# A change to a kernel

A Trainium2 kernel in Tile. Each change is traced through the code before it is run; then its result is given, and at the end why.

## The inputs

From the reference program:

~~~python
D_MODEL = 2048
BATCH = 1
SEQ = 256
DEPTH = 2
CHUNK = 64
N_META = 16
D_FF = 4 * D_MODEL
MIX_WIDTH = D_MODEL
POOL_WIDTH = MIX_WIDTH // 2
POOL_WINDOWS = (2, 4, 8, 16)
POOL_GROUP = POOL_WIDTH // len(POOL_WINDOWS)
SSM_WIDTH = MIX_WIDTH - POOL_WIDTH
SSM_GROUP_CH = 16
SSM_GROUPS = SSM_WIDTH // SSM_GROUP_CH
SSM_STATE = 64
DT_MIN = 0.001
DT_MAX = 0.1
HEAD_DIM = 128
N_HEADS = D_MODEL // HEAD_DIM
N_KV_HEADS = 4
KV_GROUP = N_HEADS // N_KV_HEADS
IDX_HEADS = 16
IDX_DIM = 64
ROPE_THETA = 500000.0
ROPE_FRAC = 4
TOPK_MAX = 256
Q_BLOCK = 128
EPS = 1e-6
N_EVEN = (DEPTH + 1) // 2
N_ODD = DEPTH // 2
Q_W = N_HEADS * HEAD_DIM
KV_W = N_KV_HEADS * HEAD_DIM
IQ_W = IDX_HEADS * IDX_DIM
C_IN_WIDTH = Q_W + 2 * KV_W + IQ_W + IDX_DIM + IDX_HEADS
kernel_name = 'hybrid_pool_s5_dsa_block'
_drawn_inputs = setup_inputs
def setup_inputs(seed: int = 0) -> dict:
    key = jax.random.key(seed)
    ks = jax.random.split(key, 24)
    f32 = jnp.float32
    def nrm(k, shape, s):
        return jax.random.normal(k, shape, f32) * s
    n_idx = jnp.arange(SSM_STATE, dtype=f32)
    return {
        'x': nrm(ks[0], (BATCH, SEQ, D_MODEL), 1.0),
        'meta': nrm(ks[1], (N_META, D_MODEL), 1.0),
        'norm_g': 1.0 + nrm(ks[2], (DEPTH, 4, D_MODEL), 0.02),
        'ab_w_in': nrm(ks[3], (N_EVEN, D_MODEL, MIX_WIDTH), D_MODEL ** -0.5),
        'pool_w': nrm(ks[4], (N_EVEN, len(POOL_WINDOWS), POOL_GROUP, POOL_GROUP), POOL_GROUP ** -0.5),
        'pool_scale': 1.0 + nrm(ks[5], (N_EVEN, POOL_WIDTH), 0.02),
        's5_lambda_re': -0.5 + nrm(ks[6], (N_EVEN, SSM_GROUPS, SSM_STATE), 0.01),
        's5_lambda_im': math.pi * n_idx + nrm(ks[7], (N_EVEN, SSM_GROUPS, SSM_STATE), 0.01),
        's5_log_dt': jax.random.uniform(ks[8], (N_EVEN, SSM_GROUPS), f32, math.log(DT_MIN), math.log(DT_MAX)),
        's5_b_re': nrm(ks[9], (N_EVEN, SSM_GROUPS, SSM_STATE, SSM_GROUP_CH), (2.0 * SSM_GROUP_CH) ** -0.5),
        's5_b_im': nrm(ks[10], (N_EVEN, SSM_GROUPS, SSM_STATE, SSM_GROUP_CH), (2.0 * SSM_GROUP_CH) ** -0.5),
        's5_c_re': nrm(ks[11], (N_EVEN, SSM_GROUPS, SSM_GROUP_CH, SSM_STATE), (2.0 * SSM_STATE) ** -0.5),
        's5_c_im': nrm(ks[12], (N_EVEN, SSM_GROUPS, SSM_GROUP_CH, SSM_STATE), (2.0 * SSM_STATE) ** -0.5),
        's5_d': nrm(ks[13], (N_EVEN, SSM_GROUPS, SSM_GROUP_CH), 1.0),
        's5_w_glu': nrm(ks[14], (N_EVEN, SSM_WIDTH, SSM_WIDTH), SSM_WIDTH ** -0.5),
        'ab_w_out': nrm(ks[15], (N_EVEN, MIX_WIDTH, D_MODEL), MIX_WIDTH ** -0.5),
        'c_w_in': nrm(ks[16], (N_ODD, D_MODEL, C_IN_WIDTH), D_MODEL ** -0.5),
        'c_w_out': nrm(ks[17], (N_ODD, Q_W, D_MODEL), Q_W ** -0.5),
        'mlp_w1': nrm(ks[18], (DEPTH, D_MODEL, D_FF), D_MODEL ** -0.5),
        'mlp_w2': nrm(ks[19], (DEPTH, D_FF, D_MODEL), D_FF ** -0.5),
    }
def setup_inputs(seed=0):
    import zlib
    import numpy as np
    out = dict(_drawn_inputs(seed))
    spreads = {}
    factors = {}
    for name, (base, spread) in spreads.items():
        noise = np.random.default_rng([zlib.crc32(name.encode()), seed]).standard_normal(out[name].shape)
        drawn = base * np.exp(spread * noise) if base else spread * noise
        out[name] = __import__('jax').numpy.asarray(drawn.astype(out[name].dtype))
    for name, factor in factors.items():
        out[name] = (out[name] * factor).astype(out[name].dtype)
    return out
~~~

## The kernel

This version passes the check below. Parts that the changes do not touch are left out, as marked.

~~~python
import math
from contextlib import ExitStack, nullcontext
import numpy as np
import concourse.bass as bass
import concourse.tile as tile
from concourse import mybir
F32 = mybir.dt.float32
F32R = mybir.dt.float32r
I32 = mybir.dt.int32
AF = mybir.ActivationFunctionType
ALU = mybir.AluOpType
AX = mybir.AxisListType.X
MULT, ADD, SUB, MAX = ALU.mult, ALU.add, ALU.subtract, ALU.max
T = 272
D = 2048
META = 16
CHUNK = 64
EPS = 1e-6
NCH = 16
WINDOWS = (2, 4, 8, 16)
L = 8
NK = T // L
NUNIT = 8
TOPK = 64
NH = 16
HD = 128
NEG = -3.0e38
MASKED = 1.0e30
MAGIC = 12582912.0
N_HALF = 684
def f32split(x, bits):
    m, e = math.frexp(x)
    return math.ldexp(math.floor(m * 2 ** bits) / 2 ** bits, e)
class Stream:
    def __init__(self, nc, tc, wall, raw, wp):
        self.nc, self.tc, self.wall, self.raw, self.wp, self.hold = nc, tc, wall, raw, wp, None
        self.plan = []
        self.last = None
        self.marks = []
    def slots(self, pool, bufs, first=True):
        x, y = [(pool, bufs)] * bufs, [(self.wp, 4)] * 4
        self.pools, self.start = x + y if first else y + x, len(self.plan)
    def mark(self, label):
        self.marks.append((label, self.last.ins.name))
    def next(self, what, size=1024, whole=False):
        nc, i = self.nc, len(self.plan)
        self.plan.append(what)
        src = self.raw.tile([128, 1024], F32, name="wraw")
        n = 256 if i == 0 else 1024
        for o in range(0, 1024, n):
            nc.sync.dma_start(out=src[:, o:o + n], in_=self.wall[i][:, o:o + n])
        if whole:
            return src
        if self.hold and i >= self.hold[0]:
            with self.tc.issue_after(self.hold[1]), self.tc.issue_after(self.hold[2]):
                return self.parts(i, src, size)
        return self.parts(i, src, size)
    def parts(self, i, src, size):
        nc = self.nc
        hl, bufs = self.pools[(i - self.start) % len(self.pools)]
        hi = hl.tile([128, 1024], F32R, name="whi", bufs=bufs)
        lo = hl.tile([128, 1024], F32R, name="wlo", bufs=bufs)
        n = 256 if i == 0 else size
        for o in range(0, size, n):
            x = slice(o, o + n)
            nc.scalar.activation(out=hi[:, x], in_=src[:, x], func=AF.Copy)
            nc.vector.tensor_tensor(out=lo[:, x], in0=src[:, x], in1=hi[:, x].bitcast(F32), op=SUB)
        return hi, lo
def build(ctx, nc, tc, A, out, dbg=None, stop=None):
    vec, act, pe, sp, pool = nc.vector, nc.scalar, nc.tensor, nc.sync, nc.gpsimd
    sq = nc.gpsimd
    dbg = dbg or (lambda name, ap: None)
    keep = ctx.enter_context(tc.tile_pool(name="keep", bufs=1))
    resid = ctx.enter_context(tc.tile_pool(name="resid", bufs=2))
    apool = ctx.enter_context(tc.tile_pool(name="apool", bufs=4))
    wr = ctx.enter_context(tc.tile_pool(name="wr", bufs=4))
    small = ctx.enter_context(tc.tile_pool(name="small", bufs=3))
    tmp = ctx.enter_context(tc.tile_pool(name="tmp", bufs=4))
    mm = ctx.enter_context(tc.tile_pool(name="mm", bufs=2, space=bass.MemoryType.PSUM))
    sd = ctx.enter_context(tc.tile_pool(name="sd", bufs=4, space=bass.MemoryType.PSUM))
    dram = ctx.enter_context(tc.tile_pool(name="dram", bufs=1, space=bass.MemoryType.DRAM))
    wp = ctx.enter_context(tc.tile_pool(name="wp", bufs=4))
    st = Stream(nc, tc, A["wall"], wr, wp)
    ones = keep.tile([128, 128], F32, name="ones")
    vec.memset(ones, 1.0)
    eps = keep.tile([128, 1], F32, name="eps")
    vec.memset(eps, EPS)
    act.activation(out=eps, in_=eps, func=AF.Copy)
    g_t = keep.tile([128, 2, 4, NCH], F32, name="g_t")
    act.dma_start(out=g_t, in_=A["gT"])
    h = [resid.tile([128, 8, T], F32, name="h") for _ in range(2)]
    def load_h(c, n=4, queue=sp):
        queue.dma_start(out=h[c // 8][:, c % 8:c % 8 + n, :], in_=A["hT"][:, c:c + n, :])
# ... lines 94 to 96 left out
    ident = keep.tile([128, 128], F32, name="ident")
    spare = keep.tile([128, 1], F32, name="spare")
    vec.memset(spare, 1.0)
    def hx(c, t0=0):
        return h[c // 8][:, c % 8, t0:]
    def hx2(c, k, t0=0):
        return h[c // 8][:, c % 8:c % 8 + k, t0:]
    def pt2():
        return mm.tile([128, 2, 512], F32, name="mm")
    def ps1():
        return sd.tile([128, 512], F32, name="sd")
    def busy(o, k, after=None):
        with tc.high_priority(600):
            for _ in range(k):
                with tc.issue_after(after) if after else nullcontext():
                    after = pe.matmul(out=o[:, 384:512], lhsT=ones, rhs=ones, start=True, stop=True, skip_group_check=True).ins
    class Pair:
        def __init__(self, wide):
            self.t = [pt2()] if wide else [ps1(), ps1()]
        def m(self, i):
            return self.t[0][:, i, :] if len(self.t) == 1 else self.t[i]
        def spans(self, n, o=0):
            if len(self.t) == 1:
                return [(0, 2, self.t[0][:, :, o:o + n])]
            return [(i, 1, x[:, None, o:o + n]) for i, x in enumerate(self.t)]
    def tt(out, in0, in1, op):
        return vec.tensor_tensor(out=out, in0=in0, in1=in1, op=op)
    def soon():
        return tc.high_priority(600)
    def stt(out, in0, scalar, in1, op0, op1):
        return vec.scalar_tensor_tensor(out=out, in0=in0, scalar=scalar, in1=in1, op0=op0, op1=op1)
    def tsc(out, in0, s1, s2, op0, op1=None):
        if op1 is None:
            vec.tensor_scalar(out=out, in0=in0, scalar1=s1, scalar2=None, op0=op0)
        else:
            vec.tensor_scalar(out=out, in0=in0, scalar1=s1, scalar2=s2, op0=op0, op1=op1)
    def copy(out, in_, scale=1.0):
        return act.activation(out=out, in_=in_, func=AF.Copy, scale=scale)
    def split(hi, lo, src):
        copy(hi, src)
        tt(lo, src, hi.bitcast(F32), SUB)
    def three(o, wh, wl, ah, al, first, last):
        pe.matmul(out=o, lhsT=wh, rhs=ah, start=first, stop=False)
        pe.matmul(out=o, lhsT=wh, rhs=al, start=False, stop=False)
        st.last = pe.matmul(out=o, lhsT=wl, rhs=ah, start=False, stop=last)
    def two(o, wh, wl, both, ah, first, last):
        pe.matmul(out=o, lhsT=wh, rhs=both, start=first, stop=False, skip_group_check=True)
        st.last = pe.matmul(out=o[:, :256], lhsT=wl, rhs=ah, start=False, stop=last, skip_group_check=True)
    def linear(name, groups, kcs, actf, n, row0=0, col0=0, before=None, mid=None, m_outer=False,
               wide=None):
        pts = [Pair(i < 2 and not m_outer) for i in range(len(groups))]
        nq = len(kcs) // 4
        def product(pt, w, q, i, m):
            s = slice(i * 256 + m * 128, i * 256 + m * 128 + 128)
            c, ends = kcs[4 * q + i], (q == 0 and i == 0, q == nq - 1 and i == 3)
            if wide:
                two(pt.m(m), w[0][:, s], w[1][:, s], wide(c), actf(c)[0], *ends)
            else:
                three(pt.m(m)[:, :n], w[0][:, s], w[1][:, s], *actf(c), *ends)
        for q in range(nq):
            if before:
                before(q)
            for pt, g in zip(pts, groups):
                w = st.next((name, row0 + q * 512, 4, col0 + g * 256, 256))
                if mid and pt is pts[0]:
                    mid(q)
                for i, m in [(i, m) for m in range(2) for i in range(4)] if m_outer and q == nq - 1 else \
                        [(i, m) for i in range(4) for m in range(2)]:
                    product(pt, w, q, i, m)
        return pts
    class Sums:
        def __init__(self, n, late=2):
            self.n, self.late, self.squares = n, late, []
            self.acc = small.tile([128, T], F32, name="sqacc", bufs=2)
        def add(self, c, src):
            n = self.n
            if c == 0:
                act.activation(out=self.acc[:, :n], in_=src, func=AF.Square)
                return
            sq = tmp.tile([128, T], F32, name="sq", tag="t1", bufs=4)
            act.activation(out=sq[:, :n], in_=src, func=AF.Square)
            if c < NCH - self.late:
                tt(self.acc[:, :n], self.acc[:, :n], sq[:, :n], ADD)
            else:
                self.squares.append(sq)
        def totals(self, w, t0=0, runs=4, ps=None):
            ps = ps or ps1()
            parts = [self.acc] + self.squares
            for j, x in enumerate(parts):
                for i in range(runs):
                    self.end = pe.matmul(out=ps[:w, i:i + 1], lhsT=x[:, t0 + i * w:t0 + i * w + w], rhs=ones[:, 0:1],
                                         start=j == 0 and i == 0, stop=j == len(parts) - 1, skip_group_check=True)
            return ps
    def rstd_from(ps, w, n=4):
        v, s, r, t = (small.tile([128, 4], F32, name=x)[:w, :n] for x in ("nv", "ns", "nr", "nt"))
        act.activation(out=s, in_=ps[:w, :n], func=AF.Sqrt, bias=eps[:w], scale=1.0 / D)
        tsc(v, ps[:w, :n], 1.0 / D, EPS, MULT, ADD)
        vec.reciprocal(out=v, in_=v)
        tt(r, s, v, MULT)
        stt(t, s, -0.5, r, MULT, MULT)
        stt(r, t, 1.5, r, ADD, MULT)
        return r
    def root_table(last):
        with tc.issue_after(last.ins):
            act.activation(out=spare, in_=spare, func=AF.Sqrt)
    def bcast(r, w, ps=None):
        ps = ps or ps1()
        dg = tmp.tile([128, T], F32, name="dg", tag="t1", bufs=4)[:w, :4 * w]
        tt(dg.rearrange("p (i q) -> p i q", i=4), ident[:w, None, :w].to_broadcast([w, 4, w]),
           r[:, :, None].to_broadcast([w, 4, w]), MULT)
        bcast.last = pe.matmul(out=ps[:, :4 * w], lhsT=ones[:w, :], rhs=dg, start=True, stop=True, skip_group_check=True)
        return ps[:, :4 * w]
    def keep_bcast(r, w, ps=None):
        o = small.tile([128, T], F32, name="rb", bufs=2)
        copy(o[:, :4 * w], bcast(r, w, ps))
        return o
    def act_tiles():
        hi = [apool.tile([128, 8, T], F32R, name="a") for _ in range(2)]
        lo = [apool.tile([128, 8, T], F32R, name="a") for _ in range(2)]
        return hi, lo
    def side_by_side():
        x = [apool.tile([128, 8, T], F32R, name="a").rearrange("p (c s) t -> p c s t", s=2) for _ in range(4)]
        return [[y[:, :, s, :] for y in x] for s in range(2)] + [x]
    def chunk(hl, s, c, t0=0, n=None):
        k = 16 // len(hl[s])
        return hl[s][c // k][:, c % k, t0:t0 + (n or T - t0)]
    def acts(hl, t0=0, n=None):
        return lambda c: (chunk(hl, 0, c, t0, n), chunk(hl, 1, c, t0, n))
    def normed_split(layer, i, c, hl, t0=0):
        hi, lo = chunk(hl, 0, c, t0), chunk(hl, 1, c, t0)
        g = g_t[:, layer, i, c:c + 1]
        x = copy(hi, hx(c, t0), scale=g)
        stt(lo, hx(c, t0), g, hi.bitcast(F32), MULT, SUB)
        return x
    def residual(layer, i, mix, sums, t0, after):
        n = T - t0
        bt = ps1()
        ps = sums.totals(n // 4)
# ... lines 235 to 239 left out
        kept = small.tile([128, T], F32, name="rb", bufs=2)[:, :n]
        d = []
        def quarter(q):
            for c in (0, 1, 2) if q == 0 else (4 * q, 4 * q + 2):
# ... lines 244 to 247 left out
                t = tmp.tile([128, 2, T], F32, name="rt", tag="t2", bufs=4)[:, :k, :n]
# ... lines 249 to 256 left out
    def mlp(layer, a, t0, hpool, quarter):
        n = T - t0
        aget = acts(a, t0, n)
        wide = (lambda c: a[2][c // 4][:, c % 4, :, t0:]) if len(a) == 3 else None
        r = []
        sums = Sums(n, 0)
        facc = [resid.tile([128, 8, T], F32, name="acc") for _ in range(2)]
        def fx(c, k):
            return facc[c // 8][:, c % 8:c % 8 + k, :n]
        osums = Sums(n)
        w1, w2 = f"w1_{layer}", f"w2_{layer}"
        def squares(q):
            quarter(q)
            for c in range(max(0, 4 * q - 4), 4 * q):
                sums.add(c, hx(c, t0))
        def last_squares(q):
            if q == 3:
                for c in range(12, 16):
                    sums.add(c, hx(c, t0))
        def taken(g, pt, force=False):
            o = {}
            for (m, k, x), (_, _, y) in zip(pt.spans(n), pt.spans(n, 256 if wide else 0)):
                if force or wide:
                    o[g, m] = tmp.tile([128, 2, T], F32, name="rl", tag="t2", bufs=4)[:, :k, :n]
                    copy(o[g, m], y if wide else x)
                    if wide:
                        tt(o[g, m], o[g, m], x, ADD)
            return o
        def out1(g, pt, raws, fh, fl):
            raws = raws or taken(g, pt)
            for m, k, x in pt.spans(n):
                c = 2 * g + m
                rb = r[0][:, None, :n].to_broadcast([128, k, n])
                rl = raws[g, m] if raws else tmp.tile([128, 2, T], F32, name="rl", tag="t2", bufs=4)[:, :k, :n]
                stt(rl, rl if raws else x, 0.0, rb, MAX, MULT)
                act.activation(out=rl, in_=rl, func=AF.Square)
                split(fh[c // 8][:, c % 8:c % 8 + k, :n], fl[c // 8][:, c % 8:c % 8 + k, :n], rl)
        for b in range(4):
            fh = [hpool.tile([128, 8, T], F32R, name="f") for _ in range(2)]
            fl = [hpool.tile([128, 8, T], F32R, name="f") for _ in range(2)]
# ... lines 297 to 305 left out
                def spread(q):
                    if q == 2:
                        with tc.high_priority(250), tc.issue_after(st.last.ins):
                            r.append(keep_bcast(root, n // 4, ps))
                        for g, pt in zip(gs, pts):
                            out1(g, pt, raws, fh, fl)
# ... lines 312 to 337 left out
        return fx, osums
    def by_tokens(get, pts, name, row, col, qs, t_outer=False):
        ws = [st.next((name, row + 256 * q, 2, col, 512)) for q in qs]
        order = [(j, i, t) for j in range(len(qs)) for i in range(2) for t in range(2)]
        for j, i, t in sorted(order, key=lambda x: x[2]) if t_outer else order:
            (hi, lo), c = ws[j], 2 * qs[j] + i
            ah, al = get(c)
            s, w = slice(128 * t, 128 * t + 128), slice(512 * i, 512 * i + 512)
            three(pts[t], ah[:, s], al[:, s], hi[:, w], lo[:, w], c == 0, c == NCH - 1)
    def tail(b, fget, facc):
        f = [x.rearrange("p c t -> p (c t)")[:, :D] for x in facc]
        if b == 3:
            ht = [apool.tile([128, 8, T], F32, name="a").rearrange("p c t -> p (c t)")[:, :D] for _ in range(2)]
            gb = apool.tile([128, 8, T], F32, name="a").rearrange("p c t -> p (c t)")[:, :D]
# ... lines 352 to 358 left out
        ss = small.tile([128, 2, 4], F32, name="ss", bufs=1)
        for g in range(4):
# ... lines 361 to 368 left out
            for t in range(2):
# ... lines 370 to 374 left out
                if b == 3:
                    sq = tmp.tile([128, 2 * T], F32, name="sq", tag="t2", bufs=4)[:, :512]
                    act.activation(out=sq, in_=x, func=AF.Square, accum_out=ss[:, t, g:g + 1])
                    fg = tmp.tile([128, 2 * T], F32, name="fg", tag="t2", bufs=4)[:, :512] if end else x
# ... lines 379 to 387 left out
    def mixer0(mx):
        a = act_tiles()
        aget = acts(a)
        kd = dram.tile([NUNIT, 128, 15 * 16], F32, name="kd")
        qd = dram.tile([NUNIT, 128, 1024], F32, name="qd")
        lam = mx.tile([128, 3, 32], F32, name="lam")
        Uf = mx.tile([128, 64 * NK + 32], F32, name="U")
        Sf = mx.tile([128, 64 * NK + 32], F32, name="S")
        U, S = (x[:, :64 * NK].rearrange("p (x k) -> p x k", k=NK) for x in (Uf, Sf))
        for x in (Uf, Sf):
            pool.memset(x[:, 64 * NK:], 0.0)
        un = resid.tile([128, 8, T], F32, name="acc")
        w = T // 4
        tags = {"q": 2, "w": 1, "p": 2, "m1": 2, "qq": 2, "ut": 2}
        same = {"qq": "m1", "qr": "q", "yt": "ut", "pwa": "q", "pwb": "w"}
        def st_tile(name):
            tag = same.get(name, name)
            return mx.tile([128, 4 * T if tag == "p" else 1024], F32, name=name, tag=tag, bufs=tags[tag])[:, :1024]
        sums0 = Sums(T, 0)
        def squares(q):
            for c in range(4 * q, 4 * q + 4):
                sums0.add(c, hx(c))
        def prepare(q):
            if q == 0:
                act.dma_start(out=lam, in_=A["lam"])
                sq.dma_start(out=ident, in_=A["ident"])
            for c in range(4 * q, 4 * q + 4):
                normed_split(0, 0, c, a)
            if q:
                squares(q - 1)
        def ahead(q):
            if q < 3:
                load_h(4 * q + 4)
        def u_out(gs, pts):
            for g, pt in zip(gs, pts):
                for m, k, x in pt.spans(T):
                    tt(un[:, 2 * g + m:2 * g + m + k, :], x, rb[:, None, :].to_broadcast([128, k, T]), MULT)
# ... lines 425 to 444 left out
        pw = ssm_powers(mx, lam, st_tile)
        tz = []
        def toeplitz():
            p = len(tz)
            t = resid.tile([128, 8 * T], F32, name="tz", tag="h")[:, :2048].rearrange("p (u g x) -> p u g x", u=2, g=8)
            src = kd[2 * p:2 * p + 2].rearrange("u (g c) x -> c (u g) x", c=16)
            for j in range(L):
                sq.dma_start(out=t[16 * j:16 * j + 16].rearrange("p u g x -> p (u g) x"),
                             in_=src[:, :, 112 - 16 * j:240 - 16 * j])
            tz.append(t)
        work = ssm_tables(mx, pw, st_tile, u_in, U, S, kd, qd, toeplitz)
        count = [0]
        def fill(q):
            if count[0] % 3 == 0:
                next(work)
            count[0] += 1
        for g in (3,):
            u_out([g], linear("ab_in", [g], range(16), aget, T, col0=1024, before=fill))
        st.mark("in_ssm")
        up = resid.tile([128, 8, T], F32, name="acc")
        rc = mx.tile([128, 4, 16], F32, name="rc")
        sq.dma_start(out=rc, in_=A["rcount"])
        psc = mx.tile([128, 8], F32, name="psc")
        sq.dma_start(out=psc, in_=A["pscale"])
        def difference(g, win):
            u = up[:, 2 * g:2 * g + 2, :]
            cur, sh = u, 1
            while sh < win:
                nxt = tmp.tile([128, 2, T], F32, name="win", tag="t2", bufs=4)
                copy(nxt[:, :, :sh], cur[:, :, :sh])
                tt(nxt[:, :, sh:], cur[:, :, sh:], cur[:, :, :T - sh], ADD)
                cur, sh = nxt, sh * 2
            tt(cur[:, :, :16], cur[:, :, :16], rc[:, g:g + 1, :].to_broadcast([128, 2, 16]), MULT)
            stt(u[:, :, 16:], cur[:, :, 16:], 1.0 / win, u[:, :, 16:], MULT, SUB)
            tt(u[:, :, :16], cur[:, :, :16], u[:, :, :16], SUB)
        for g, win in enumerate(WINDOWS):
            pt, = linear("ab_in", [g], range(16), aget, T, before=fill)
            tt(up[:, 2 * g:2 * g + 2, :], pt.t[0][:, :, :T], rb[:, None, :].to_broadcast([128, 2, T]), MULT)
            difference(g, win)
        st.mark("in_pool")
        yp = [apool.tile([128, 8, T], F32R, name="a") for _ in range(2)]
        for g in range(4):
            if g % 2 == 0:
                wp = st.next(("pool", g * 256, 4, 0, 256), whole=True)
            pt = pt2()
            for k in range(2):
                for m in range(2):
                    o = (g % 2) * 512 + k * 256 + m * 128
                    st.last = pe.matmul(out=pt[:, m, :T], lhsT=wp[:, o:o + 128], rhs=up[:, 2 * g + k, :],
                                        start=k == 0, stop=k == 1)
            for m in range(2):
                c = 2 * g + m
                copy(yp[0][:, c, :], pt[:, m, :T], scale=psc[:, c:c + 1])
                stt(yp[1][:, c, :], pt[:, m, :T], psc[:, c:c + 1], yp[0][:, c, :].bitcast(F32), MULT, SUB)
        dbg("yp_hi", yp[0].bitcast(F32))
        st.mark("pool_w")
        g2 = [mx.tile([128, 4 * T], F32, name=f"g2{i}", tag="p", bufs=2).rearrange("p (c t) -> p c t", c=4) for i in range(2)]
        gl = [apool.tile([128, 8, T], F32R, name="a") for _ in range(2)]
        mix = [resid.tile([128, 8, T], F32, name="acc") for _ in range(2)]
        yget = lambda c: (yp[0][:, c, :], yp[1][:, c, :])
        def rest():
            for _ in work:
                yield
            yield from y_out(mx, pw, st_tile, Uf, Sf, S, toeplitz, tz, qd, gl, g2, turned)
        turned = []
        outs = rest()
        for g in range(8):
            pt, = linear("ab_out", [g], range(8), yget, T, before=lambda q: next(outs, None))
            copy(mix[g // 4][:, (2 * g) % 8:(2 * g) % 8 + 2, :], pt.t[0][:, :, :T])
        for _ in outs:
            pass
        st.mark("out1")
        ys = [apool.tile([128, 8, T], F32R, name="a") for _ in range(2)]
        gget = lambda c: (gl[0][:, c, :], gl[1][:, c, :])
        for gs in ([0, 1, 2], [3]):
            with tc.issue_after(turned[0]):
                pts = linear("glu", gs, range(8), gget, T)
            for g, pt in zip(gs, pts):
                for m, k, x in pt.spans(T):
                    c = slice(2 * g + m, 2 * g + m + k)
                    w2 = tmp.tile([128, 2, T], F32, name="rl", tag="t2", bufs=4)[:, :k]
# ... lines 526 to 533 left out
        h[:] = [resid.tile([128, 8, T], F32, name="h") for _ in range(2)]
        for q in range(4):
            load_h(4 * q)
        sums = Sums(T)
# ... lines 538 to 547 left out
    def ssm_powers(mx, lam, st_tile):
        space = [st_tile("pwa"), st_tile("pwb")]
        n = [0]
        def t(dt=F32, w=32):
            if (n[0] % 1024) + w > 1024:
                n[0] += 1024 - n[0] % 1024
            x = space[n[0] // 1024][:, n[0] % 1024:n[0] % 1024 + w]
            n[0] += w
            return x.bitcast(dt) if dt != F32 else x
# ... lines 557 to 608 left out
        def floor_half(o, x):
            tsc(o, x, 0.5, -0.25, MULT, ADD)
            tsc(o, o, MAGIC, None, ADD)
            tsc(o, o, MAGIC, None, SUB)
# ... lines 613 to 639 left out
        vec.reciprocal(out=den, in_=den)
# ... lines 641 to 648 left out
        f1 = mx.tile([128, 32, 2], F32, name="f1")
        f2 = mx.tile([128, 32, 2], F32, name="f2")
# ... lines 651 to 673 left out
        ard = mx.tile([128, 32, 2, 9], F32, name="ard")
        aix = mx.tile([128, 32, 2, 9], F32, name="aix")
        for i in range(2):
            vec.tensor_copy(ard[:, :, i, :], pr)
        vec.tensor_copy(aix[:, :, 0, :], pi)
        tsc(aix[:, :, 1, :], pi, -1.0, None, MULT)
        return f1, f2, ard, aix
    def ssm_tables(mx, pw, st_tile, u_in, U, S, kd, qd, toeplitz):
        f1, f2, ard, aix = pw
        kp = [mx.tile([128, 15 * 16], F32, name=f"kp{i}") for i in range(2)]
        xb = [mx.tile([128, 8, 2, 16], F32, name=f"xb{i}") for i in range(2)]
        for i in range(2):
            pool.memset(kp[i][:, :112], 0.0)
            pool.memset(xb[i], 0.0)
        sh = [128, 8, 8, 16]
        dk = mx.tile([128, NUNIT, 16], F32, name="dk")
        sq.dma_start(out=dk, in_=A["dk"])
        vec.memset(S[:, :, 0], 0.0)
        def first(i):
            bc = mx.tile([128, 528], F32, name="bc", tag="bc", bufs=2)[:, :512].rearrange("p (x a c) -> p x a c", x=4, a=8)
# ... lines 694 to 697 left out
            x1 = mx.tile([128, 8, 16], F32, name="x1", bufs=2)
            x2 = mx.tile([128, 8, 16], F32, name="x2", bufs=2)
# ... lines 700 to 726 left out
            return x1, x2, ad, ax
        def second(i, x1, x2, ad, ax):
            p, w = st_tile("p"), st_tile("w")
            p4, w4 = (x.rearrange("p (a j c) -> p a j c", a=8, j=8) for x in (p, w))
# ... lines 731 to 734 left out
                m1 = st_tile("m1")
# ... lines 736 to 750 left out
        for i in range(NUNIT):
# ... lines 752 to 755 left out
            if i in (3, 5):
                toeplitz()
            yield
    def y_out(mx, pw, st_tile, Uf, Sf, S, toeplitz, tz, qd, gl, g2, turned):
        a8, x8 = pw[2][:, :, :, 8], pw[3][:, :, :, 8]
        qs = {}
        def load(i):
            qs[i] = st_tile("qr" if i % 2 else "qq")
            sq.dma_start(out=qs[i], in_=qd[i])
        def sums_of(p):
            yt = st_tile("yt")
            pc = [ps1(), ps1()]
            def at(u, g):
                return pc[g % 2][64 * u:64 * u + 64, 128 * (g // 2):128 * (g // 2) + 128]
            for g in range(8):
                for u in range(2):
                    x = NK * (16 * p + 8 * u + g)
                    pe.matmul(out=at(u, g), lhsT=Uf[:, x:x + 64], rhs=tz[p][:, u, g, :],
                              start=g < 2, stop=False, skip_group_check=True)
            for a in range(4):
                for r in range(2):
                    for g in range(2):
                        for u in range(2):
                            half = slice(64 * g, 64 * g + 64)
                            x = NK * (16 * p + 8 * u + 2 * a + r)
                            last = pe.matmul(out=at(u, 2 * a + g), lhsT=Sf[half, x:x + 64],
                                             rhs=qs[2 * p + u][half, 256 * a + 128 * r:256 * a + 128 * r + 128],
                                             start=False, stop=r == 1, skip_group_check=True)
            v = yt.rearrange("p (j g c) -> p g j c", g=8, j=L)
            for x in range(2):
                copy(v[:, x::2], pc[x].rearrange("p (a j c) -> p a j c", a=4, j=L))
            return yt, last.ins
        def turned_back(p, yt):
            n = 64 + NK
            y = tmp.tile([128, 2, T], F32, name="y", tag="t2", bufs=4)
            for x in range(2):
                pd = ps1()
                for j in range(4):
                    o = 128 * (4 * x + j)
                    last = pe.transpose(pd[:, n * j:n * j + n], yt[:n, o:o + 128], ident[:n, :n])
                for u in range(2):
                    (copy if u else vec.tensor_copy)(
                        y[:, u].rearrange("p (k j) -> p j k", j=L)[:, 4 * x:4 * x + 4, :],
                        pd[:, :4 * n].rearrange("p (j k) -> p j k", k=n)[:, :, 64 * u:64 * u + NK])
            w = tmp.tile([128, 2, T], F32, name="w", tag="t2", bufs=4)
            act.activation(out=w, in_=y, func=AF.Square)
            tsc(w, w, 0.044715, 1.0, MULT, ADD)
            tt(w, w, y, MULT)
            act.activation(out=w, in_=w, func=AF.Tanh, scale=math.sqrt(2.0 / math.pi))
            i = 2 * p
            z = g2[i // 4][:, i % 4:i % 4 + 2, :]
            stt(z, w, 1.0, y, ADD, MULT)
            copy(gl[0][:, i:i + 2, :], z, scale=0.5)
            stt(gl[1][:, i:i + 2, :], z, 0.5, gl[0][:, i:i + 2, :].bitcast(F32), MULT, SUB)
            return last.ins
        for k in range(2, NK):
            hp = S[:, :, k - 1].rearrange("p (a r) -> p a r", r=2)
            hk = S[:, :, k].rearrange("p (a r) -> p a r", r=2)
            w1 = mx.tile([128, 32, 2], F32, name="w1", bufs=2)
            w2 = mx.tile([128, 32, 2], F32, name="w2", bufs=2)
            tt(w1, a8, hp, MULT)
            tt(w2, x8, hp[:, :, ::-1], MULT)
            tt(hk, hk, w1, ADD)
            tt(hk, hk, w2, ADD)
            if k == 16:
                for i in range(4):
                    load(i)
                for _ in range(2):
                    toeplitz()
            if k % 4 == 0:
                yield
        yield
        end, yts = None, []
        for step in range(NUNIT // 2 + 1):
            with soon():
                if step < NUNIT // 2:
                    if step + 2 < NUNIT // 2:
                        load(2 * step + 4)
                        load(2 * step + 5)
                    with tc.issue_after(end) if end else nullcontext():
                        yt, end = sums_of(step)
                    yts.append(yt)
                    yield
                if step:
                    with tc.issue_after(end):
                        end = turned_back(step - 1, yts[step - 1])
                    yield
        turned.append(end)
    def mixer1(a, at, quarter):
        aget = acts(a)
        scale = HD ** -0.5
        nkeys = (META + 128, T)
        first = (0, META + 128)
        gs = [0, 1, 2]
        sums = Sums(T, 0)
        def squares(q):
            quarter(q)
            for c in range(max(0, 4 * q - 4), 4 * q):
                sums.add(c, hx(c))
        def last_squares(q):
            if q == 3:
                for c in range(12, 16):
                    sums.add(c, hx(c))
        pts = linear("c_in", gs, range(16), aget, T, col0=2048, before=squares, mid=last_squares)
        rbank, xbank = ps1(), ps1()
        with tc.high_priority(250):
            root = rstd_from(sums.totals(T // 4, ps=rbank), T // 4)
        xk = xbank[:, :T]
        def index_keys(x):
            hi, lo = st.next(("c_in", 1024 * x, 8, 4096, 80), 640)
            for i in range(8):
                ah, al = aget(8 * x + i)
                three(xk[:80, :], hi[:, 80 * i:80 * i + 80], lo[:, 80 * i:80 * i + 80], ah, al,
                      x == 0 and i == 0, x == 1 and i == 7)
        index_keys(0)
        with tc.high_priority(250), tc.issue_after(st.last.ins):
            rb = keep_bcast(root, T // 4, rbank)
        slot = resid.tile([128, 8 * T], F32, name="acc")
        K = slot[:, :4 * T].rearrange("p (h t) -> p h t", h=4)
        bias = slot[:, 4 * T:6 * T].rearrange("p (q t) -> p q t", q=2)
        KI = slot[:, 6 * T:7 * T]
        V = at.tile([128, 3, 512], F32, name="V")
        rk = at.tile([32, 4, T], F32, name="rk", tag="xs", bufs=2)
        sp.dma_start(out=rk, in_=A["rope_k"])
        rp = at.tile([128, 2, 2, 24], F32, name="rp")
        sp.dma_start(out=rp, in_=A["rope_q"])
        def kv_out(g, pt):
            for m, k, x in pt.spans(T):
                rbb = rb[:, None, :].to_broadcast([128, k, T])
                if g < 2:
                    tt(K[:, 2 * g + m:2 * g + m + k, :], x, rbb, MULT)
                    continue
                vt = tmp.tile([128, 2, T], F32, name="vt", tag="t2", bufs=4)[:, :k]
                tt(vt, x, rbb, MULT)
                for i in range(k):
                    pv = ps1()
                    for c in range(3):
                        n = min(128, T - 128 * c)
                        pe.transpose(pv[:n, 128 * c:128 * c + 128], vt[:, i, 128 * c:128 * c + n], ident)
                    o = 256 * (g - 2) + 128 * (m + i)
                    copy(V[:, 0:2, o:o + 128], pv[:, 0:256].rearrange("p (c d) -> p c d", c=2))
                    copy(V[:16, 2, o:o + 128], pv[:16, 256:384])
        for g, pt in zip(gs, pts):
            kv_out(g, pt)
        index_keys(1)
        rq = small.tile([128, 2], F32, name="rq", bufs=1)
        vec.tensor_copy(rq, rstd_from(sums.totals(128, META, 2), 128, 2))
        tt(KI[0:64], xk[0:64, :], rb[0:64], MULT)
        tt(KI[64:80], xk[64:80, :], rb[64:80], MULT)
        sw = at.tile([32, 4, T], F32, name="sw", tag="xs", bufs=2)
        vec.stream_shuffle(out=sw, in_=K[0:32], mask=[(i + 16) % 32 for i in range(32)])
        tt(sw, sw, rk[:, 1:2, :].to_broadcast([32, 4, T]), MULT)
        tt(K[0:32], K[0:32], rk[:, 0:1, :].to_broadcast([32, 4, T]), MULT)
        tt(K[0:32], K[0:32], sw, ADD)
        sk = at.tile([32, 4, T], F32, name="sk", tag="xs", bufs=2)[:, 0, :]
        vec.stream_shuffle(out=sk, in_=KI[0:32], mask=[(i + 8) % 16 if i < 16 else i for i in range(32)])
# ... lines 912 to 914 left out
        wi = small.tile([128, 2, 16], F32, name="wi", bufs=1)
        pw = ps1()
# ... lines 917 to 920 left out
        def queries(col, hd, r0, nh):
# ... lines 922 to 935 left out
            x = at.tile([128, 2, 512], F32, name="xs", tag="xs", bufs=2)
# ... lines 937 to 942 left out
            w = at.tile([128, 4, 2, nh, half], F32, name="rw", tag="rw")
# ... lines 944 to 950 left out
        QI = resid.tile([128, 8, T], F32, name="acc")
# ... lines 952 to 962 left out
        for hh in range(16):
            s = slice(64 * (hh % 2), 64 * (hh % 2) + 64)
            rl = tmp.tile([128, 2 * T], F32, name="rl", tag="t2", bufs=4)
# ... lines 966 to 977 left out
        mk = tmp.tile([128, 2, T], F32, name="mk", tag="t2", bufs=4)
        sp.dma_start(out=mk, in_=A["mask"])
        wk = tmp.tile([128, 2, T], F32, name="wk", tag="t2", bufs=4)
        for t in range(2):
# ... lines 982 to 985 left out
            for r in range(TOPK // 8):
                m8 = small.tile([128, 8], F32, name="m8", bufs=2)
# ... lines 988 to 992 left out
        ao = [at.tile([128, 2, 256], F32R, name="ao", bufs=16) for _ in range(NH)]
        qts, lgs, pts = {}, {}, {}
        def project(g):
            for x in queries(512 * g, 128, 0, 4):
                yield
            for i in range(4):
                pq = ps1()
                for t in range(2):
                    pe.transpose(pq[:, 128 * t:128 * t + 128], x[:, t, 128 * i:128 * i + 128], ident)
                qt = at.tile([128, 256], F32, name="qt", bufs=5)
                copy(qt, pq[:, :256])
                qts[4 * g + i] = qt
        def weigh(hh):
            qt, kv = qts[hh], hh // 4
            lg = tmp.tile([128, 2, T], F32, name="lg", tag="t2", bufs=4)
            sm = small.tile([128, 2, 4], F32, name="sm")
# ... lines 1009 to 1022 left out
        def turned(hh):
            lg = lgs.pop(hh)
            p0 = tmp.tile([128, 384], F32, name="p0", tag="t2", bufs=4)
            p1 = at.tile([16, 128], F32, name="p1", bufs=3)
# ... lines 1027 to 1036 left out
        def attend(hh):
            (p0, p1), kv = pts.pop(hh), hh // 4
            po = ps1()
            o = slice(128 * kv, 128 * kv + 128)
            pe.matmul(out=po[:, 0:256], lhsT=V[:, 0, o], rhs=p0[:, 0:256], start=True, stop=False)
            pe.matmul(out=po[:, 128:256], lhsT=V[:, 1, o], rhs=p0[:, 256:384], start=False, stop=False)
            pe.matmul(out=po[:, 64:128], lhsT=V[:16, 1, o], rhs=p1[:, 0:64], start=False, stop=False)
            pe.matmul(out=po[:, 192:256], lhsT=V[:16, 2, o], rhs=p1[:, 64:128], start=False, stop=True)
            hi, lo = ao[hh][:, 0], ao[hh][:, 1]
            copy(hi, po[:, :256])
            tt(lo, po[:, :256], hi.bitcast(F32), SUB)
        pt, = linear("c_in", [3], range(16), aget, T, col0=2048)
        first_queries = project(0)
        for _ in range(3):
# ... lines 1051 to 1053 left out
        for _ in first_queries:
# ... lines 1055 to 1072 left out
        mix = [resid.tile([128, 8, T], F32, name="acc") for _ in range(2)]
        sums = Sums(256)
# ... lines 1075 to 1089 left out
    def to_next(layer, i, a, t0=0):
        return lambda c: normed_split(layer, i, c, a, t0)
    def scope(name, bufs):
        return tc.tile_pool(name=name, bufs=bufs, reuse_waits="tile")
    with scope("mx", 1) as mx:
        st.slots(mx, 0)
        mix, sums = mixer0(mx)
# ... lines 1097 to 1100 left out
        f, sums = mlp(0, a, 0, hp, quarter)
# ... lines 1102 to 1105 left out
        mix, sums = mixer1(a, at, quarter)
# ... lines 1107 to 1112 left out
def pair_layout(x):
    g, n = x.shape[:2]
    r = x.reshape((g // 2, 2 * n) + x.shape[2:])
    return np.moveaxis(r, 1, 0)
# ... lines 1117 to 1145 left out
    for half in (16, 8):
# ... lines 1147 to 1168 left out
def matrices(x):
    m = {"ab_in": x["ab_w_in"][0], "ab_out": x["ab_w_out"][0], "glu": x["s5_w_glu"][0],
         "pool": x["pool_w"][0].reshape(1024, 256), "c_in": x["c_w_in"][0], "c_out": x["c_w_out"][0]}
    for i in range(2):
        m[f"w1_{i}"] = x["mlp_w1"][i]
        m[f"w2_{i}"] = x["mlp_w2"][i]
    return m
def pack(plan, x):
    m = matrices(x)
    wall = np.zeros((len(plan), 128, 1024), np.float32)
    for i, (name, row, nk, col, nc) in enumerate(plan):
        w = m[name][row:row + 128 * nk, col:col + nc].reshape(nk, 128, nc)
        wall[i, :, :nk * nc] = w.transpose(1, 0, 2).reshape(128, nk * nc)
    return wall
def kernel(**inputs):
# ... lines 1184 to 1189 left out
    A = {k: nc.dram_tensor(k, v.shape, F32, kind="ExternalInput").ap() for k, v in arrays.items()}
    A["wall"] = nc.dram_tensor("wall", (N_HALF, 128, 1024), F32, kind="ExternalInput").ap()
    out = nc.dram_tensor("out", (T - META, D), F32, kind="ExternalOutput").ap()
# ... lines 1193 to 1199 left out
~~~

## The check

Each version is built for the chip and then run in the instruction-level simulator with its race detector on. The run must end, and the outputs must be finite and agree with the reference within bounds. A version can fail by a data race, a semaphore race, a deadlock, NaN or inf, wrong values, a read of memory that it has not written, or a refusal by the build. The simulator fills memory that was never written with NaN and refuses most reads of bytes that still belong to an earlier tile. Tile gives a tile its slot at its first write; tiles of one tag take their slots in the order in which the code first writes them, while other ready work may be reordered; a deadlock over slots is found when the kernel is built.

## Change 1, to the kernel above

~~~diff
--- before.py
+++ after.py
@@ -27,7 +27,7 @@
 NEG = -3.0e38
 MASKED = 1.0e30
 MAGIC = 12582912.0
-N_HALF = 684
+N_HALF = 686
 def f32split(x, bits):
     m, e = math.frexp(x)
     return math.ldexp(math.floor(m * 2 ** bits) / 2 ** bits, e)
@@ -449,8 +449,8 @@
             t = resid.tile([128, 8 * T], F32, name="tz", tag="h")[:, :2048].rearrange("p (u g x) -> p u g x", u=2, g=8)
             src = kd[2 * p:2 * p + 2].rearrange("u (g c) x -> c (u g) x", c=16)
             for j in range(L):
-                sq.dma_start(out=t[16 * j:16 * j + 16].rearrange("p u g x -> p (u g) x"),
-                             in_=src[:, :, 112 - 16 * j:240 - 16 * j])
+                toeplitz.last = sq.dma_start(out=t[16 * j:16 * j + 16].rearrange("p u g x -> p (u g) x"),
+                                             in_=src[:, :, 112 - 16 * j:240 - 16 * j]).ins
             tz.append(t)
         work = ssm_tables(mx, pw, st_tile, u_in, U, S, kd, qd, toeplitz)
         count = [0]
@@ -477,25 +477,27 @@
             tt(cur[:, :, :16], cur[:, :, :16], rc[:, g:g + 1, :].to_broadcast([128, 2, 16]), MULT)
             stt(u[:, :, 16:], cur[:, :, 16:], 1.0 / win, u[:, :, 16:], MULT, SUB)
             tt(u[:, :, :16], cur[:, :, :16], u[:, :, :16], SUB)
-        for g, win in enumerate(WINDOWS):
-            pt, = linear("ab_in", [g], range(16), aget, T, before=fill)
-            tt(up[:, 2 * g:2 * g + 2, :], pt.t[0][:, :, :T], rb[:, None, :].to_broadcast([128, 2, T]), MULT)
-            difference(g, win)
-        st.mark("in_pool")
         yp = [apool.tile([128, 8, T], F32R, name="a") for _ in range(2)]
-        for g in range(4):
-            if g % 2 == 0:
-                wp = st.next(("pool", g * 256, 4, 0, 256), whole=True)
+        def pooled(g):
+            wp = st.next(("pool", g * 256, 2, 0, 256), whole=True)
             pt = pt2()
             for k in range(2):
                 for m in range(2):
-                    o = (g % 2) * 512 + k * 256 + m * 128
+                    o = k * 256 + m * 128
                     st.last = pe.matmul(out=pt[:, m, :T], lhsT=wp[:, o:o + 128], rhs=up[:, 2 * g + k, :],
                                         start=k == 0, stop=k == 1)
             for m in range(2):
                 c = 2 * g + m
                 copy(yp[0][:, c, :], pt[:, m, :T], scale=psc[:, c:c + 1])
                 stt(yp[1][:, c, :], pt[:, m, :T], psc[:, c:c + 1], yp[0][:, c, :].bitcast(F32), MULT, SUB)
+        for g, win in enumerate(WINDOWS):
+            pt, = linear("ab_in", [g], range(16), aget, T, before=fill)
+            tt(up[:, 2 * g:2 * g + 2, :], pt.t[0][:, :, :T], rb[:, None, :].to_broadcast([128, 2, T]), MULT)
+            difference(g, win)
+            if g:
+                with tc.issue_after(st.last.ins):
+                    pooled(g - 1)
+        st.mark("in_pool")
         dbg("yp_hi", yp[0].bitcast(F32))
         st.mark("pool_w")
         g2 = [mx.tile([128, 4 * T], F32, name=f"g2{i}", tag="p", bufs=2).rearrange("p (c t) -> p c t", c=4) for i in range(2)]
@@ -505,11 +507,17 @@
         def rest():
             for _ in work:
                 yield
-            yield from y_out(mx, pw, st_tile, Uf, Sf, S, toeplitz, tz, qd, gl, g2, turned)
-        turned = []
+            yield from y_out(mx, pw, st_tile, Uf, Sf, S, toeplitz, tz, qd, gl, g2, turned, anchor)
+        turned, anchor = [], []
         outs = rest()
+        def between(q):
+            if q == 1 and g == 0:
+                pooled(3)
+            if q == 0 and g == 0:
+                anchor.append(st.last.ins)
+            next(outs, None)
         for g in range(8):
-            pt, = linear("ab_out", [g], range(8), yget, T, before=lambda q: next(outs, None))
+            pt, = linear("ab_out", [g], range(8), yget, T, before=between)
             copy(mix[g // 4][:, (2 * g) % 8:(2 * g) % 8 + 2, :], pt.t[0][:, :, :T])
         for _ in outs:
             pass
@@ -677,9 +685,17 @@
             vec.tensor_copy(ard[:, :, i, :], pr)
         vec.tensor_copy(aix[:, :, 0, :], pi)
         tsc(aix[:, :, 1, :], pi, -1.0, None, MULT)
-        return f1, f2, ard, aix
+        steps = [(ard[:, :, :, 8], aix[:, :, :, 8])]
+        for i in range(3):
+            (r, x), (r2, x2, w) = steps[-1], (mx.tile([128, 32, 2], F32, name=f"step{i}{j}") for j in range(3))
+            tt(r2, r, r, MULT)
+            tt(w, x, x, MULT)
+            tt(r2, r2, w, SUB)
+            stt(x2, r, 2.0, x, MULT, MULT)
+            steps.append((r2, x2))
+        return f1, f2, ard, aix, steps
     def ssm_tables(mx, pw, st_tile, u_in, U, S, kd, qd, toeplitz):
-        f1, f2, ard, aix = pw
+        f1, f2, ard, aix, _ = pw
         kp = [mx.tile([128, 15 * 16], F32, name=f"kp{i}") for i in range(2)]
         xb = [mx.tile([128, 8, 2, 16], F32, name=f"xb{i}") for i in range(2)]
         for i in range(2):
@@ -756,29 +772,31 @@
             if i in (3, 5):
                 toeplitz()
             yield
-    def y_out(mx, pw, st_tile, Uf, Sf, S, toeplitz, tz, qd, gl, g2, turned):
-        a8, x8 = pw[2][:, :, :, 8], pw[3][:, :, :, 8]
+    def y_out(mx, pw, st_tile, Uf, Sf, S, toeplitz, tz, qd, gl, g2, turned, anchor):
         qs = {}
         def load(i):
             qs[i] = st_tile("qr" if i % 2 else "qq")
             sq.dma_start(out=qs[i], in_=qd[i])
-        def sums_of(p):
-            yt = st_tile("yt")
-            pc = [ps1(), ps1()]
-            def at(u, g):
-                return pc[g % 2][64 * u:64 * u + 64, 128 * (g // 2):128 * (g // 2) + 128]
+        pcs = {}
+        def at(p, u, g):
+            return pcs[p][g % 2][64 * u:64 * u + 64, 128 * (g // 2):128 * (g // 2) + 128]
+        def own(p):
+            pcs[p] = [ps1(), ps1()]
             for g in range(8):
                 for u in range(2):
                     x = NK * (16 * p + 8 * u + g)
-                    pe.matmul(out=at(u, g), lhsT=Uf[:, x:x + 64], rhs=tz[p][:, u, g, :],
-                              start=g < 2, stop=False, skip_group_check=True)
+                    last = pe.matmul(out=at(p, u, g), lhsT=Uf[:, x:x + 64], rhs=tz[p][:, u, g, :],
+                                     start=g < 2, stop=False, skip_group_check=True)
+            return last.ins
+        def carried(p):
+            yt, pc = st_tile("yt"), pcs[p]
             for a in range(4):
                 for r in range(2):
                     for g in range(2):
                         for u in range(2):
                             half = slice(64 * g, 64 * g + 64)
                             x = NK * (16 * p + 8 * u + 2 * a + r)
-                            last = pe.matmul(out=at(u, 2 * a + g), lhsT=Sf[half, x:x + 64],
+                            last = pe.matmul(out=at(p, u, 2 * a + g), lhsT=Sf[half, x:x + 64],
                                              rhs=qs[2 * p + u][half, 256 * a + 128 * r:256 * a + 128 * r + 128],
                                              start=False, stop=r == 1, skip_group_check=True)
             v = yt.rearrange("p (j g c) -> p g j c", g=8, j=L)
@@ -808,36 +826,51 @@
             copy(gl[0][:, i:i + 2, :], z, scale=0.5)
             stt(gl[1][:, i:i + 2, :], z, 0.5, gl[0][:, i:i + 2, :].bitcast(F32), MULT, SUB)
             return last.ins
-        for k in range(2, NK):
-            hp = S[:, :, k - 1].rearrange("p (a r) -> p a r", r=2)
-            hk = S[:, :, k].rearrange("p (a r) -> p a r", r=2)
-            w1 = mx.tile([128, 32, 2], F32, name="w1", bufs=2)
-            w2 = mx.tile([128, 32, 2], F32, name="w2", bufs=2)
-            tt(w1, a8, hp, MULT)
-            tt(w2, x8, hp[:, :, ::-1], MULT)
-            tt(hk, hk, w1, ADD)
-            tt(hk, hk, w2, ADD)
-            if k == 16:
-                for i in range(4):
-                    load(i)
-                for _ in range(2):
-                    toeplitz()
-            if k % 4 == 0:
-                yield
-        yield
-        end, yts = None, []
+        Sr = S.rearrange("p (a r) k -> p a r k", r=2)
+        def onward(step, to, frm):
+            r, x = step
+            n = len(range(*to.indices(NK)))
+            w1, w2 = (st_tile(y)[:, :64 * n].rearrange("p (a r k) -> p a r k", a=32, r=2) for y in ("w", "yt"))
+            shape = [128, 32, 2, n]
+            tt(w1, r[:, :, :, None].to_broadcast(shape), Sr[:, :, :, frm], MULT)
+            tt(w2, x[:, :, :, None].to_broadcast(shape), Sr[:, :, ::-1, frm], MULT)
+            tt(Sr[:, :, :, to], Sr[:, :, :, to], w1, ADD)
+            tt(Sr[:, :, :, to], Sr[:, :, :, to], w2, ADD)
+        s8, s16, s32, s64 = pw[4]
+        for i in range(4):
+            load(i)
+        for p in range(2):
+            own(p)
+            toeplitz()
+        for step, to, frm in ((s8, slice(2, 33, 2), slice(1, 32, 2)), (s16, slice(4, 33, 4), slice(2, 31, 4)),
+                              (s32, slice(8, 33, 8), slice(4, 29, 8)), (s64, slice(16, 17), slice(8, 9)),
+                              (s64, slice(24, 25), slice(16, 17)), (s64, slice(32, 33), slice(24, 25)),
+                              (s32, slice(12, 29, 8), slice(8, 25, 8)), (s16, slice(6, 31, 4), slice(4, 29, 4)),
+                              (s8, slice(3, 34, 2), slice(2, 33, 2))):
+            with soon():
+                onward(step, to, frm)
+            yield
+        while not anchor:
+            yield
+        end, yts = anchor[0], []
+        def behind():
+            return tc.issue_after(end)
         for step in range(NUNIT // 2 + 1):
             with soon():
                 if step < NUNIT // 2:
+                    if step > 1:
+                        with behind():
+                            end = own(step)
                     if step + 2 < NUNIT // 2:
-                        load(2 * step + 4)
-                        load(2 * step + 5)
-                    with tc.issue_after(end) if end else nullcontext():
-                        yt, end = sums_of(step)
+                        with tc.issue_after(toeplitz.last):
+                            load(2 * step + 4)
+                            load(2 * step + 5)
+                    with behind():
+                        yt, end = carried(step)
                     yts.append(yt)
                     yield
                 if step:
-                    with tc.issue_after(end):
+                    with behind():
                         end = turned_back(step - 1, yts[step - 1])
                     yield
         turned.append(end)
@@ -858,18 +891,17 @@
                     sums.add(c, hx(c))
         pts = linear("c_in", gs, range(16), aget, T, col0=2048, before=squares, mid=last_squares)
         rbank, xbank = ps1(), ps1()
-        with tc.high_priority(250):
-            root = rstd_from(sums.totals(T // 4, ps=rbank), T // 4)
-        xk = xbank[:, :T]
+        xk, root = xbank[:, :T], []
         def index_keys(x):
             hi, lo = st.next(("c_in", 1024 * x, 8, 4096, 80), 640)
             for i in range(8):
+                if x == 0 and i == 4:
+                    with tc.high_priority(250), tc.issue_after(st.last.ins):
+                        root.append(rstd_from(sums.totals(T // 4, ps=rbank), T // 4))
                 ah, al = aget(8 * x + i)
                 three(xk[:80, :], hi[:, 80 * i:80 * i + 80], lo[:, 80 * i:80 * i + 80], ah, al,
                       x == 0 and i == 0, x == 1 and i == 7)
         index_keys(0)
-        with tc.high_priority(250), tc.issue_after(st.last.ins):
-            rb = keep_bcast(root, T // 4, rbank)
         slot = resid.tile([128, 8 * T], F32, name="acc")
         K = slot[:, :4 * T].rearrange("p (h t) -> p h t", h=4)
         bias = slot[:, 4 * T:6 * T].rearrange("p (q t) -> p q t", q=2)
@@ -895,11 +927,13 @@
                     o = 256 * (g - 2) + 128 * (m + i)
                     copy(V[:, 0:2, o:o + 128], pv[:, 0:256].rearrange("p (c d) -> p c d", c=2))
                     copy(V[:16, 2, o:o + 128], pv[:16, 256:384])
+        index_keys(1)
+        with tc.high_priority(250), tc.issue_after(st.last.ins):
+            rb = keep_bcast(root[0], T // 4, rbank)
+        rq = small.tile([128, 2], F32, name="rq", bufs=1)
+        vec.tensor_copy(rq, rstd_from(sums.totals(128, META, 2), 128, 2))
         for g, pt in zip(gs, pts):
             kv_out(g, pt)
-        index_keys(1)
-        rq = small.tile([128, 2], F32, name="rq", bufs=1)
-        vec.tensor_copy(rq, rstd_from(sums.totals(128, META, 2), 128, 2))
         tt(KI[0:64], xk[0:64, :], rb[0:64], MULT)
         tt(KI[64:80], xk[64:80, :], rb[64:80], MULT)
         sw = at.tile([32, 4, T], F32, name="sw", tag="xs", bufs=2)
~~~

### Trace

1. The hunks in diff order.
 - `N_HALF` 684 to 686: size of `wall`.
 - `toeplitz.last`: keeps the last `tz` DMA instruction (resid tag `h`).
 - `pooled(g)`: one 256-row weight piece per group, a `pt2()` (pool mm, bufs 2), writes to `yp` (apool tag `a`, bufs 4). The calls move into the window loop, and group 3 into `between`.
 - `between`: collects `anchor`, runs `outs`.
 - `steps`: nine [128, 32, 2] tiles in mx; `pw` gains a fifth member.
 - `own`/`carried`: `sums_of` cut in two, sharing `pcs` (sd, bufs 4).
 - `onward`: a tree scan over `S` replaces the serial one; uses st_tile `w` and `yt`.
 - The step loop: new `issue_after` edges.
 - mixer1: `root`, `rb`, `rq` and `index_keys(1)` reordered.

2. `N_HALF`. Before, the pool weights took a piece at g=0 and at g=2, two pieces; now there are four. 684 + 2 = 686. The entry `("pool", g*256, 2, 0, 256)` packs 2 x 256 = 512 columns, and `o` reaches 256 + 128 + 128 = 512. The rest of `wall[i]` is zeros and is not used. This count agrees.

3. `toeplitz.last`. It is set inside `toeplitz`, first called by unit 3 of `ssm_tables`, and read at step 0 of `y_out`, long after. The name exists when read.

4. `between`. `linear` with `range(8)` has nq = 2. At g=0, q=0 it appends `st.last.ins`, the last matmul of `pooled(2)`, and the products then read `yp` chunks 0 to 3 (groups 0, 1). At q=1 `pooled(3)` writes chunks 6, 7 before the products of chunks 4 to 7. `g` is mixer0's loop variable, read at call time, so it holds the current group. Every chunk is written in program order before its read.

5. Scan arithmetic. `x` has opposite signs in r=0 and r=1, so one step is r·I + x·J with J² = -I. The square has r² - x² and 2rx, which `tt`, `tt`, `tt`, `stt` form. Trips: s8 fills 2,4..32 from 1,3..31 (16 each); s16 fills 4..32 from 2..30 (8 each); s32 fills 8,16,24,32 from 4,12,20,28. s64 then carries 8 to 16, 16 to 24 and 24 to 32. Downward, 12,20,28 come from 8,16,24, 6..30 from 4..28 (7 each), and 3..33 from 2..32 (16 each). Distances 1, 2, 4, 8 match the powers. Index 33 is reached with NK = 34, and column 1 needs no carry. Scratch is 64 x 16 = 1024 columns, the width of `st_tile`. All operands are fp32 in SBUF from partition 0, so the Trainium skill's hazard for Vector inputs starting in different quadrants does not arise. The values are right.

6. `own`/`carried`. `own(0)` and `own(1)` take all four sd slots. Does another sd tile need one before `carried(0)`? The ab_out products and `pooled(3)` use mm; the next `ps1()` calls are in `turned_back(0)`, after `carried(0)` and `carried(1)`. The flag `start=g < 2` starts each bank once per 64-partition half; later groups write other columns. The Trainium skill's PSUM page says a matmul without the first flag overwrites where the bit is clear and adds where it is set, so `carried` adds onto `own`. `tz[2]` needs `tz[0]`'s slot, whose readers in `own(0)` precede `toeplitz()` in the code. This closes.

7. `yt` slots (tag ut, 2): `carried(2)` needs that of `yt` 0, and `turned_back(0)` was traced at step 1. It closes as well.

8. mx space: nine tiles of 256 bytes add 2304, and the four `w1`/`w2` slots remove 1024, so 1280 bytes more per partition. is left open here: lines of `ssm_powers` and `first` are left out, so the total is not formed. The verdict does not rest on it.

9. `yp` and tag `a`. `yp` is `[apool.tile([128, 8, T], F32R, name="a") for _ in range(2)]`. Who holds the slots of `a`? mixer0 opens with `a = act_tiles()`: two `hi` and two `lo` tiles, all named `a`, in `apool` with bufs=4. All four slots are taken. `aget = acts(a)` reads all four in every ab_in linear: chunks 0 to 7 from the first of each pair, 8 to 15 from the second. The last such linear is window g=3. So no slot is free for `yp` until g=3's matmuls have run. In the earlier code `yp` was first written only after that loop. Now `pooled(0)` writes `yp[0]` by `copy(yp[0][:, c, :], pt[:, m, :T], ...)` after window g=1. Is this only a delay, or does it close a cycle?

10. Run the mm slots, X and Y. First writes of tag mm come in code order: window 0, window 1, pooled 0, window 2, pooled 1, window 3, pooled 2.
 - window 0 takes X, its `tt` into `up` frees X; window 1 takes Y.
 - pooled 0 takes X. X is freed only by the `copy` and `stt` into `yp`, which wait for a slot of `a`.
 - window 1's `tt` frees Y; window 2 takes Y, its `tt` frees Y.
 - pooled 1 takes Y (its matmuls read `up` chunks 2, 3, which exist). Y too is freed only by writes into `yp`.
 - window 3 needs X or Y for its first matmul. Both are held.

11. The cycle: window 3's matmuls wait for an mm slot; both mm slots wait for writes into `yp`; `yp[0]` waits for a tile of `a` to be released; each tile of `a` is released only after window 3's matmuls read it. Could reordering help? Window 3 may not take its mm slot ahead of pooled 1, as tiles of a tag are first written in code order. If pooled 0 or pooled 1 were held back, window 3 would still come after them in the tag. Could another pool supply the tile? `linear` with one group makes `Pair(True)`, which is `pt2()`, and `pooled` calls `pt2()`; `mm` has bufs=2. The left-out lines cannot take away the later reads, since `linear("ab_in", [g], range(16), aget, ...)` is printed. The cycle holds on every schedule.

12. mixer1. `root` is appended within `index_keys(0)` at i == 4, after `st.last` was set by i = 3. `rb` is made from `root[0]` after `index_keys(1)`, before `kv_out` reads it. `rbank` is used by `totals`, then by `bcast`, in order through `root`. Two `rstd_from` calls use small tiles nv, ns, nr, nt with bufs=3, and `rb` is made from `root` before the second of them in the code. The three wide or split pairs (two mm tiles, two sd tiles) plus `rbank` and `xbank` fill the four sd slots; the second `rstd_from` calls `sums.totals(128, META, 2)`, which takes another `ps1()`, and so needs `rbank`'s release after `bcast` and its copy, both traced before. This closes.

13. Weighing. The scan, the split accumulation and the mixer1 order hold by the printed lines. The early first write of `yp` while `a` fills apool, with two mm slots behind it, closes a cycle of slots that no order opens. Slot deadlocks are found at the build, so the forecast is that the build reports a deadlock. A refusal for space is a minor possibility that the printed lines do not support.

Verdict before the run: it deadlocks (chance of passing: 3 in 100).

### Result

The version deadlocked.

~~~text
DeadlockException: Deadlock detected!
Tile a_987 (needed by I-1343, InstActivation from kernel.py::134) is waiting for a slot of tag 'a' (without tag= or offset=, a tile's tag is its name) of pool 'apool' (bufs=4); all of that tag's slots are held by a_102, a_103, a_104, a_105.
Tile whi_1834 (needed by I-1836, InstActivation from kernel.py::66) is waiting for a slot of tag 'whi' (without tag= or offset=, a tile's tag is its name) of pool 'wp' (bufs=4); all of that tag's slots are held by whi_1583, whi_1613, whi_1672, whi_1702.
Tile mm_1580 (needed by I-1587, InstMatmult from kernel.py::139) is waiting for a slot of tag 'mm' (without tag= or offset=, a tile's tag is its name) of pool 'mm' (bufs=2); all of that tag's slots are held by mm_1338, mm_1571.
Tile wraw_1993 (needed by I-1994, InstDMACopy from kernel.py::51) is waiting for a slot of tag 'wraw' (without tag= or offset=, a tile's tag is its name) of pool 'wr' (bufs=4); all of that tag's slots are held by wraw_1746, wraw_1832, wraw_1862, wraw_1902.
Tile h_3364 (needed by I-3366, InstDMACopy from kernel.py::93) is waiting for a slot of tag 'h' (without tag= or offset=, a tile's tag is its name) of pool 'resid' (bufs=2); all of that tag's slots are held by tz_2508, tz_2535.
Tile qq_2815 (needed by I-2816, InstDMACopy from kernel.py::779) is waiting for a slot of tag 'm1' of pool 'mx' (bufs=2); all of that tag's slots are held by qq_2482, qq_2486.
Tile qr_2817 (needed by I-2818, InstDMACopy from kernel.py::779) is waiting for a slot of tag 'q' of pool 'mx' (bufs=2); all of that tag's slots are held by qr_2484, qr_2488.
If the tiles on a line above must be live at the same time, raise bufs= for their tag or give some of them another tag.
  line 1227, in kernel: with tile.TileContext(nc) as tc, ExitStack() as ctx:
~~~

## Trying a fix

Steps 9 to 11 found it: `a_987` is `yp`, wanted by I-1343 while `a_102` to `a_105` keep apool's four slots; `mm_1338` and `mm_1571` are pooled 0 and 1, and `mm_1580` is window 3. PSUM must be emptied without touching `yp` until window 3 ends.

~~~diff
--- before.py
+++ after.py
@@ -489,6 +489,8 @@
             for m in range(2):
                 c = 2 * g + m
-                copy(yp[0][:, c, :], pt[:, m, :T], scale=psc[:, c:c + 1])
-                stt(yp[1][:, c, :], pt[:, m, :T], psc[:, c:c + 1], yp[0][:, c, :].bitcast(F32), MULT, SUB)
+                copy(up[:, c, :], pt[:, m, :T], scale=psc[:, c:c + 1])
+        def parted(g):
+            c = slice(2 * g, 2 * g + 2)
+            split(yp[0][:, c, :], yp[1][:, c, :], up[:, c, :])
         for g, win in enumerate(WINDOWS):
             pt, = linear("ab_in", [g], range(16), aget, T, before=fill)
@@ -498,4 +500,6 @@
                 with tc.issue_after(st.last.ins):
                     pooled(g - 1)
+        for g in range(3):
+            parted(g)
         st.mark("in_pool")
         dbg("yp_hi", yp[0].bitcast(F32))
@@ -514,4 +518,5 @@
             if q == 1 and g == 0:
                 pooled(3)
+                parted(3)
             if q == 0 and g == 0:
                 anchor.append(st.last.ins)
~~~

Each pooled result now goes back into the two `up` chunks that its own matmuls have finished reading, so its mm slot frees without tag `a`. `yp` is first written after window 3, when `a` can be released, and every chunk is split before ab_out reads it. No tile is added. The main risk is hidden: the change's 1280 extra bytes in mx, or another slot cycle in the scan. Chance of passing: 72 in 100.

The patched version passed the check.

The run confirms that the build no longer deadlocks and that the outputs agree in the simulator; the patched version was not run on a chip. The patch cures the fault: the pool products stay in the window loop and their PSUM tiles are emptied into `up`. It gives up writing `yp` for groups 0 to 2 during that loop. `pooled(3)` takes the same route, though it runs after window 3 and was no part of the cycle. No run tested `parted(3)` or any other hunk alone.

## Why change 1 failed

The deciding rule comes from the stated check: slots of one tag are taken in the order in which the code first writes the tiles. A tile whose slot frees only after the loop's last matmuls must therefore not be what empties PSUM inside that loop where the PSUM tiles so held leave no slot of their tag for the loop's later trips. Before the change, `yp` was first written after window 3, the last reader of the `a` tiles.

The build stops while the instructions are being ordered, so no program exists and nothing reaches a chip.

The trace in hindsight. The forecast was right, and steps 9 to 11 decided it. Recounted: 684 + 2 = 686 pieces; 9 x 256 = 2304 bytes less 1024 gives 1280; the scan lists have 16, 8, 4, 1, 1, 1, 3, 7 and 16 entries. Step 8 left the `mx` total open because of left-out lines, and step 6 counted `sd` users only in printed lines. The patched version keeps the scan, `own`/`carried`, the mixer1 order, the anchor at `g == 0` and `pooled(3)` inside `between`, so its pass settles those doubts for the simulator in that form.

To carry over. When a consumer is moved up into a producer loop, check whether its output tag is still fully held by that loop's inputs, and whether its PSUM tiles share slots with the loop's later trips.
